# A change to a kernel

A Trainium2 kernel in raw Bass. Each change is traced through the code before it is run; then its result is given, and at the end why.

## The inputs

From the reference program:

~~~python
D_MODEL = 1024
BATCH = 1
SEQ = 256
DEPTH = 2
MIX_WIDTH = D_MODEL
A_HEADS = 8
A_HEAD_DIM = 64
IDX_HEADS = 8
IDX_DIM = 64
TOPK_MAX = 256
Q_BLOCK = 128
B_HEADS = 4
B_KEY_DIM = 64
B_VAL_DIM = 128
GATE_RANK = 16
GATE_TAU = 16.0
CHUNK = 64
D_FF = 2816
N_EXPERTS = 8
TOP_K_EXPERTS = 2
MOE_BLOCK = 256
N_DENSE = (DEPTH + 1) // 2
N_MOE = DEPTH // 2
DN_ALPHA = (2 * DEPTH) ** 0.25
DN_BETA = (8 * DEPTH) ** -0.25
NORM_EPS = 1e-5
A_Q_W = A_HEADS * A_HEAD_DIM
A_K_W = A_HEAD_DIM
A_V_W = A_HEAD_DIM
I_Q_W = IDX_HEADS * IDX_DIM
I_K_W = IDX_DIM
I_W_W = IDX_HEADS
B_Q_W = B_HEADS * B_KEY_DIM
B_K_W = B_HEADS * B_KEY_DIM
B_V_W = B_HEADS * B_VAL_DIM
B_G_W = B_HEADS * B_VAL_DIM
B_A_W = GATE_RANK
SEG_WIDTHS = (A_Q_W, A_K_W, A_V_W, I_Q_W, I_K_W, I_W_W, B_Q_W, B_K_W, B_V_W, B_G_W, B_A_W)
VALUE_SEGS = (2, 8)
PROJ_WIDTH = A_Q_W + A_K_W + A_V_W + I_Q_W + I_K_W + I_W_W + B_Q_W + B_K_W + B_V_W + B_G_W + B_A_W
kernel_name = 'hybrid_dsa_gla_deepnorm_moe'
def setup_inputs(seed: int = 0) -> dict:
    key = jax.random.key(seed)
    ks = jax.random.split(key, 20)
    f32 = jnp.float32
    nrm = lambda k, shape: jax.random.normal(k, shape, f32)
    col_scale = jnp.concatenate([
        jnp.full((w,), DN_BETA if i in VALUE_SEGS else 1.0, f32) for i, w in enumerate(SEG_WIDTHS)])
    return {
        'x': nrm(ks[0], (BATCH, SEQ, D_MODEL)),
        'c': nrm(ks[1], (BATCH, D_MODEL)),
        'w_in': nrm(ks[2], (DEPTH, D_MODEL, PROJ_WIDTH)) * (D_MODEL ** -0.5) * col_scale,
        'w_a2': nrm(ks[3], (DEPTH, GATE_RANK, B_HEADS * B_KEY_DIM)) * (GATE_RANK ** -0.5),
        'b_a': 0.1 * nrm(ks[4], (DEPTH, B_HEADS * B_KEY_DIM)),
        'gla_norm_g': 1.0 + 0.1 * nrm(ks[5], (DEPTH, B_VAL_DIM)),
        'w_out': nrm(ks[6], (DEPTH, MIX_WIDTH, D_MODEL)) * (MIX_WIDTH ** -0.5) * DN_BETA,
        'w_mod': nrm(ks[7], (DEPTH, D_MODEL, 6 * D_MODEL)) * (D_MODEL ** -0.5) * 0.1,
        'b_mod': 0.01 * nrm(ks[8], (DEPTH, 6 * D_MODEL)),
        'ln_g': 1.0 + 0.1 * nrm(ks[9], (DEPTH, 2, D_MODEL)),
        'ln_b': 0.02 * nrm(ks[10], (DEPTH, 2, D_MODEL)),
        'ffn_w_gate': nrm(ks[11], (N_DENSE, D_MODEL, D_FF)) * (D_MODEL ** -0.5),
        'ffn_w_up': nrm(ks[12], (N_DENSE, D_MODEL, D_FF)) * (D_MODEL ** -0.5),
        'ffn_w_down': nrm(ks[13], (N_DENSE, D_FF, D_MODEL)) * (D_FF ** -0.5) * DN_BETA,
        'w_router': nrm(ks[14], (N_MOE, D_MODEL, N_EXPERTS)) * (D_MODEL ** -0.5),
        'b_router': 0.01 * nrm(ks[15], (N_MOE, N_EXPERTS)),
        'moe_w_gate': nrm(ks[16], (N_MOE, N_EXPERTS, D_MODEL, D_FF)) * (D_MODEL ** -0.5),
        'moe_w_up': nrm(ks[17], (N_MOE, N_EXPERTS, D_MODEL, D_FF)) * (D_MODEL ** -0.5),
        'moe_w_down': nrm(ks[18], (N_MOE, N_EXPERTS, D_FF, D_MODEL)) * (D_FF ** -0.5) * DN_BETA,
    }
def setup_inputs(seed=0):
    import zlib
    import numpy as np
    out = dict(_drawn_inputs(seed))
    spreads = {}
    factors = {'b_a': 4.067, 'b_mod': 2.701, 'b_router': 21.744}
    for name, (base, spread) in spreads.items():
        noise = np.random.default_rng([zlib.crc32(name.encode()), seed]).standard_normal(out[name].shape)
        drawn = base * np.exp(spread * noise) if base else spread * noise
        out[name] = __import__('jax').numpy.asarray(drawn.astype(out[name].dtype))
    for name, factor in factors.items():
        out[name] = (out[name] * factor).astype(out[name].dtype)
    return out
~~~

## The kernel

This version passes the check below. Parts that the changes do not touch are left out, as marked.

~~~python
from contextlib import ExitStack
import concourse.bass as bass
from concourse import mybir
F32 = mybir.dt.float32
F32R = mybir.dt.float32r
I32 = mybir.dt.int32
ALU = mybir.AluOpType
ACT = mybir.ActivationFunctionType
AX = mybir.AxisListType
P = 128
D = 1024
KT = D // P
T = 256
TT = T // P
# ... lines 15 to 21 left out
FC = 256
# ... lines 23 to 54 left out
FIRST_MOD = 2
GATES = {2: 0, 9: 1, 10: 2, 11: 3}
MOD_ROWS = [(m + FIRST_MOD, l, a, k) for m, (l, a) in enumerate(MODS) for k in range(KT)]
# ... lines 58 to 63 stand in the diff
ROW_BUF = (YC + YC + YC + HF + YC + HF + HF + [X0 + i for i in range(8)] + HF
           + (HF + YC) * 10
           + YC + HF + YC + HF + HF + [X0 + i for i in range(4)] + HF)
# ... lines 67 to 70 left out
def hybrid_decoder(nc, x, c, w_in, w_a2, b_a, gla_norm_g, w_out, w_mod, b_mod, ln_g, ln_b,
                   ffn_w_gate, ffn_w_up, ffn_w_down, w_router, b_router,
                   moe_w_gate, moe_w_up, moe_w_down, out):
    ctx = ExitStack()
    with ctx:
        top = [16640]
        def place(name, shape, dt=F32, at=None):
            size = 4
            for n in shape[1:]:
                size *= n
            size = (size + 31) // 32 * 32
            if at is None:
                at = top[0]
                top[0] += size
            return nc.alloc_sbuf_tensor_at(name, shape, dt, offset=at)
        def sem(name):
            return ctx.enter_context(nc.semaphore(name))
        x_sb = place("x_sb", [P, TT, D])
        hT_H = place("hT_H", [P, KT, T], F32R)
        hT_L = place("hT_L", [P, KT, T], F32R)
        hfull_at = top[0]
        hfull = place("hfull", [P, KT, T])
        ycat_at = top[0]
        ycat = place("ycat", [P, TT, D])
        rows_at = top[0]
        g_row = place("g_row", [P, D])
        lng_row = place("lng_row", [P, D])
        lnb_row = place("lnb_row", [P, D])
# ... lines 99 to 101 left out
        hid = place("hid", [P, 2, FC])
        silu_g = place("silu_g", [P, 2, FC])
# ... lines 104 to 113 left out
        stage = place("stage", [P, P])
        stage2 = place("stage2", [P, P])
        ln_cols = place("ln_cols", [P, 64])
        cols = place("cols", [P, P])
# ... lines 118 to 123 stand in the diff
        rstd = place("rstd", [P, TT])
        shift_n = place("shift_n", [P, TT])
        iw = place("iw", [P, TT, 8])
# ... lines 127 to 136 left out
        raw_g0 = place("raw_g0", [P, KT, FC])
        raw_u0 = place("raw_u0", [P, KT, FC])
        gu_H0 = place("gu_H0", [P, KT, 2 * FC], F32R)
        gu_L0 = place("gu_L0", [P, KT, 2 * FC], F32R)
        over = top[0]
        raw_g1 = place("raw_g1", [P, KT, FC])
        raw_u1 = place("raw_u1", [P, KT, FC])
        raw_d0 = place("raw_d0", [P, 2, D])
        raw_d1 = place("raw_d1", [P, 2, D])
        d_H = place("d_H", [P, 2, D], F32R)
        d_L = place("d_L", [P, 2, D], F32R)
# ... lines 148 to 153 stand in the diff
        aqT = place("aqT", [P, 4, T])
        iqT = place("iqT", [P, 4, T])
        akP = place("akP", [P, 2, T])
# ... lines 157 to 196 left out
        mod_first = place("mod_first", [P, KT, 2 * D], at=over)
# ... lines 198 to 210 left out
        assert over + 80 * 1024 <= end
# ... lines 212 to 219 left out
        xH0 = place("xH0", [P, D], F32R, at=rows_at)
        xH1 = place("xH1", [P, D], F32R, at=rows_at + 4096)
        xL0 = place("xL0", [P, D], F32R, at=rows_at + 8192)
        xL1 = place("xL1", [P, D], F32R, at=hfull_at + 4096)
        xH, xL = [xH0, xH1], [xL0, xL1]
        XB, XB_ORDER = ((4, 5), (6, 3)), ((0, 0), (1, 0), (1, 1), (0, 1))
        yH = place("yH", [P, D], F32R, at=hfull_at)
        yL = place("yL", [P, D], F32R, at=spare_at + 4096)
        def half(tokens, i):
            return tokens[:, 4 * i:4 * i + 4, :].rearrange("p a b -> p (a b)").rearrange("p (k n) -> p k n", k=KT)
        xgH = [half(hT_H, i) for i in range(2)]
        xgL = [half(hT_L, i) for i in range(2)]
# ... lines 232 to 238 stand in the diff
            f_guH f_guL f_gu f_silu f_hid f_t f_tH f_tL f_dH f_dL f_d
# ... lines 240 to 249 stand in the diff
            n = ROWS_DENSE + sum(ROWS_AT_STEP[:q])
            return range(n, n + ROWS_AT_STEP[q])
        def row_landed(n):
# ... lines 253 to 258 stand in the diff
            return nc.tensor.matmul(out_ap, aL, bH, start=False, stop=last)
        def unit_parts(l, u):
            if u >= NIN:
# ... lines 262 to 277 left out
                total += 16 if n >= 0 and down else 32
            return total
        def slot_width(q):
# ... lines 281 to 290 stand in the diff
                    m, l, a, k = MOD_ROWS[n]
                    mix = int(n >= ROWS_MIX1)
                    before = row_before(n)
                    if before is not None:
                        sp.wait_ge(s["row_rd"], before + 1)
                    if n == 0:
                        sp.wait_ge(s["mod_ps"], 1)
# ... lines 298 to 303 left out
                    if n == ROWS_DENSE:
                        sp.wait_ge(s["hT_L"], 4)
                        sp.wait_ge(s["f_gu"], 2)
                        sp.wait_ge(s["x_ln"], 2)
                    if n == ROWS_MIX1:
                        sp.wait_ge(s["x_ln"], 4)
                    sp.dma_start(mod_row[mix][ROW_BUF[n]][:], w_mod[l, k * P:(k + 1) * P, a * D:(a + 1) * D])\
                        .then_inc(row_ld[ROW_BUF[n]], 16)
            def unit_load(l, u):
                if u >= 4:
                    sp.wait_ge(s["proj"], l * NU + u - 3)
                elif l:
                    if u < 2:
                        sp.wait_ge(s["f_guL"], 2 * (STEPS - 2))
                    elif u == 2:
                        sp.wait_ge(s["f_gu"], 2 * (STEPS - 1))
# ... lines 320 to 331 left out
            def dense_gu(q):
                if q == 0:
                    sp.wait_ge(s["yT_L"], 4)
# ... lines 335 to 347 stand in the diff
            for q in range(STEPS):
                if 1 <= q < STEPS - 1:
                    dense_gu(q + 1)
                if q >= 2:
                    sp.wait_ge(s["f_dL"], 2 * (q - 1))
                sp.dma_start(raw_d[q % 2][:], ffn_w_down[0, q * FC:(q + 1) * FC, :].rearrange("(k p) f -> p k f", p=P))\
                    .then_inc(f_ld["d"][q % 2], 16)
# ... lines 355 to 402 left out
            for t in range(TT):
                sp.wait_ge(s["x_ln"], 7 + t)
                sp.dma_start(out[0, t * P:(t + 1) * P, :], x_sb[:, t, :]).then_inc(s["stored"], 16)
            sp.wait_ge(s["stored"], 16 * TT)
        @block.gpsimd
        def _(pool):
            n = [0]
            def link(ins):
                n[0] += 1
                ins.then_inc(s["pool_chain"], 1)
# ... lines 413 to 419 stand in the diff
            link(pool.memset(ident[:], 0.0))
            link(pool.affine_select(out=ident[:], in_=ident[:], compare_op=ALU.not_equal, fill=1.0, base=0,
# ... lines 422 to 435 left out
            pool.memset(half_neg[:], -0.5).then_inc(s["const"], 1)
            pool.memset(tick[:, 0:1], 0.0).then_inc(s["m_used"], FREE)
            link(pool.memset(stage2[:], 0.0))
            pool.dma_start(stage2[0:32, :], ln_g.rearrange("l s (j p) -> (l s j) p", p=P)).then_inc(s["stage2_ld"], 16)
            pool.dma_start(stage2[32:64, :], ln_b.rearrange("l s (j p) -> (l s j) p", p=P)).then_inc(s["stage2_ld"], 16)
            def load_rows(ph):
                l, k = ph // 2, ph % 2
                pool.dma_start(lng_row[:], ln_g[l, k:k + 1, :].broadcast_to([P, D])).then_inc(s["rows_ld"], 16)
                pool.dma_start(lnb_row[:], ln_b[l, k:k + 1, :].broadcast_to([P, D])).then_inc(s["rows_ld"], 16)
            def norm_power(ph):
                for t in range(TT):
                    pool.wait_ge(s["mv"], ph * TT + t + 1)
                    link(pool.tensor_scalar(veps[:, t:t + 1], mv[:, t, 1:2], EPS, None, ALU.add))
                    link(pool.tensor_tensor(rstd[:, t:t + 1], veps[:, t:t + 1], half_neg[:, 0:1], ALU.pow))
                    pool.tensor_scalar(shift_n[:, t:t + 1], mv[:, t, 0:1], rstd[:, t:t + 1], -1.0, ALU.mult, ALU.mult)\
                        .then_inc(s["rstd"], 1)
            def gate_bias(l, a, row):
                pool.dma_start(row[:], b_mod[l:l + 1, a * D:(a + 1) * D].broadcast_to([P, D])).then_inc(s["brow_ld"], 16)
            def mixer(l):
                link(pool.memset(wa2[:], 0.0))
                pool.dma_start(wa2[0:RANK, :], w_a2[l]).then_inc(s["wa2_ld"], 16)
                pool.memset(baT[:], 0.0).then_inc(s["pads"], 1)
                for part in (qfP, qxP, ikP):
                    pool.memset(part[:], 0.0)
                pool.memset(akP[:], 0.0).then_inc(s["pads"], 1)
                if l:
                    pool.wait_ge(s["x_ln"], 4)
                load_rows(2 * l)
                pool.dma_start(gnorm[:], gla_norm_g[l:l + 1, :].broadcast_to([P, B_DV])).then_inc(s["gn_ld"], 16)
                for t in range(TT):
# ... lines 466 to 473 stand in the diff
            pool.wait_ge(s["x_ln"], 2)
            load_rows(1)
# ... lines 476 to 478 left out
            pool.wait_ge(s["mod_ps"], 10)
            gate_bias(1, 5, gate3_row)
            norm_power(2)
            pool.wait_ge(s["x_ln"], 6)
            pool.wait_ge(s["xsplitL"], 2)
            pool.memset(ycat[:], 0.0).then_inc(s["m_acc"], 4)
# ... lines 485 to 488 left out
        def _(act):
            A = nc.scalar.activation
            n = [0]
            def link(ins):
# ... lines 493 to 500 stand in the diff
                    act.wait_ge(s["proj"], l * NU + u - 2)
                elif l:
                    act.wait_ge(s["f_gu"], 2 * (STEPS - 1))
                dst, src = u_high[(u - PLAIN) % 3], u_raw[u % 4]
                if u in (U_IKW, U_AK):
                    A(dst[:, :, 0:P].rearrange("p k (r c) -> p k r c", r=2),
                      src[:, :, 64:P].unsqueeze(2).broadcast_to([P, KT, 2, 64]), ACT.Copy).then_inc(s["wH"], 1)
                else:
                    A(dst[:], src[:], ACT.Copy).then_inc(s["wH"], 1)
            def evacuate(l, u):
# ... lines 511 to 513 left out
                if u in (U_IQ0, U_IQ1):
                    v = u - U_IQ0
                    last = A(iqT[:, 2 * v:2 * v + 2, :], two, ACT.Copy, scale=SQ)
                elif u in (U_AQ0, U_AQ1):
                    v = u - U_AQ0
                    last = A(aqT[:, 2 * v:2 * v + 2, :], two, ACT.Copy, scale=SQ)
                elif u in (U_IKW, U_AK):
                    act.wait_ge(s["pads"], 2 * l + 2)
# ... lines 522 to 532 left out
                elif u == U_BA:
                    act.wait_ge(s["pads"], 2 * l + 1)
# ... lines 535 to 542 left out
            def high_of_tokens(ph):
                for h in range(2):
                    act.wait_ge(s["hfull"], ph * KT + 4 * h + 4)
                    A(hT_H[:, 4 * h:4 * h + 4, :], hfull[:, 4 * h:4 * h + 4, :], ACT.Copy).then_inc(s["hT_H"], 1)
# ... lines 547 to 575 left out
            def prob_copy(l, g):
                act.wait_ge(s["pt_ps"], l * NG + g + 1)
                dst = pT0[:, 4 * g:4 * g + 4, :] if g < 2 else pT1[:, 4 * (g - 2):4 * (g - 2) + 4, :]
                A(dst, bank[PT_BANK[g]][:].rearrange("p (a b) -> p a b", a=4), ACT.Copy).then_inc(s["pt_sb"], 1)
            def mixer(l):
# ... lines 581 to 604 left out
                A(at_sb[:, 2, :], bank[2][:], ACT.Copy).then_inc(s["at_sb"], 1)
# ... lines 606 to 630 left out
                act.wait_ge(s["row_rd"], 72 if l else 12)
# ... lines 632 to 634 left out
                for i, b in enumerate(YT_BANK):
                    act.wait_ge(s["yT_ps"], 4 * l + i + 1)
                    k = 2 * YT_PAIR[i]
                    A(hT_H[:, k:k + 2, :], bank[b][:].rearrange("p (a t) -> p a t", a=2), ACT.Copy).then_inc(s["yT_H"], 1)
                conv_unit(l, NIN + 3)
            mixer(0)
            def dense_conv_gu(q):
                b = (q + 1) % 2
                if q == 1:
# ... lines 644 to 652 stand in the diff
                if q + 1 < STEPS:
                    dense_conv_gu(q + 1)
                if q < STEPS:
                    act.wait_ge(s["f_gu"], 2 * q + 1)
                    if q >= 1:
                        act.wait_ge(s["f_hid"], 2 * q - 1)
                    A(silu_g[:, 0, :], bank[0][:, 0:FC], ACT.Silu).then_inc(s["f_silu"], 1)
                if q >= 1:
                    act.wait_ge(f_ld["d"][(q - 1) % 2], 16 * ((q - 1) // 2 + 1))
                    for j in range(2):
                        if q >= 2:
                            act.wait_ge(s["f_d"], 4 * (q - 1))
                        A(d_H[:, j, :], raw_d[(q - 1) % 2][:, j, :], ACT.Copy).then_inc(s["f_dH"], 1)
# ... lines 666 to 668 left out
                    A(hidT_H[:, 1], bank[7][:, 0:256].rearrange("p (a t) -> p a t", a=2), ACT.Copy).then_inc(s["f_tH"], 1)
                if q < STEPS:
                    act.wait_ge(s["f_gu"], 2 * q + 2)
                    if q >= 1:
                        act.wait_ge(s["f_hid"], 2 * q)
                    A(silu_g[:, 1, :], bank[1][:, 0:FC], ACT.Silu).then_inc(s["f_silu"], 1)
# ... lines 675 to 677 left out
                    A(hidT_H[:, 0], bank[4][:, 0:256].rearrange("p (a t) -> p a t", a=2), ACT.Copy).then_inc(s["f_tH"], 1)
            mixer(1)
            def high(pr, n, w=WMAX, ends=False):
# ... lines 681 to 684 left out
                A(high_w[g % NHIGH][:, :, 0:w], raw_w[g % NRAW][:, :, 0:w], ACT.Copy).then_inc(s["m_high"], 1)
            def silu_chunk(pr, par, cc):
                E, w = pr * 2 + par, CHUNK_W[cc % 3] // 2
                act.wait_ge(s["m_used"], pr * PER_PAIR + (FIRST + par * PER_EXPERT + GU_AT[cc] + KT if cc else KT) + FREE)
                if not isinstance(E, int) or E or cc:
                    act.wait_ge(s["m_t"], E * 6 + 2 * cc)
                for h in range(2):
                    A(he[:, h * w:(h + 1) * w], bank[h][:, 0:w], ACT.Silu).then_inc(s["m_silu"], 1)
# ... lines 693 to 705 left out
            def expert_rows(E, pr, n):
                act.wait_ge(s["m_used"], pr * PER_PAIR + FIRST + n + FREE)
                for h in range(2):
                    A(yH[:, h * 512:h * 512 + 512], bank[4 + h][:], ACT.Copy).then_inc(s["m_yH"], 1)
            def slots_of_tokens(E):
                act.wait_ge(s["m_st"], E + 1)
                A(one_S[:], bank[7][:, 0:T], ACT.Copy).then_inc(s["m_S"], 1)
# ... lines 713 to 717 left out
            for i, (t, h) in enumerate(XB_ORDER):
                act.wait_ge(s["xb_ps"], i + 1)
                if t:
                    act.wait_ge(s["x_ln"], 6)
                A(xH[t][:, h * 512:(h + 1) * 512], bank[XB[t][h]][:], ACT.Copy).then_inc(s["xsplit"], 1)
            act.wait_ge(s["lg8"], 1)
            A(v2[:, 3, :], v2[:, 2, :], ACT.Exp).then_inc(s["expd"], 1)
            for r in range(4):
# ... lines 726 to 734 stand in the diff
                for q in range(PER_EXPERT):
                    if q == 0:
                        expert_rows(E, pr, par * PER_EXPERT)
                    if q == 2:
                        slots_of_tokens(E)
                    if q == GU_AT[1] + KT:
                        silu_chunk(pr, par, 1)
                    if q == GU_AT[2]:
                        high_hidden(pr, par, 1)
                    if q == GU_AT[2] + KT:
                        silu_chunk(pr, par, 2)
# ... lines 746 to 751 left out
                    if q == GU_AT[3] + KT:
                        silu_chunk(pr, par, 3)
# ... lines 754 to 768 left out
        def _(pe):
            mm = nc.tensor.matmul
            def transposed_tokens(src, signal):
                for b in range(4):
                    for i in range(2):
                        for t in range(TT):
                            kt = 2 * b + i
                            last = nc.tensor.transpose(bank[b][:, i * T + t * P:i * T + (t + 1) * P],
                                                       src[:, t, kt * P:(kt + 1) * P], ident[:])
                    last.then_inc(s[signal], 1)
            def gate_sum(m, banks):
                for h, b in enumerate(banks):
# ... lines 781 to 800 stand in the diff
                    pe.wait_ge(w_ld[u % 4], unit_landed(l, u))
                    w = W_IN_UNITS[u][1]
                    for ct in range((w + P - 1) // P):
                        cc = slice(ct * P, min((ct + 1) * P, w))
                        for kt in range(KT):
                            if u == 0:
                                pe.wait_ge(s["hfull"], 2 * l * KT + kt + 1)
                            last = mm(b[0:min(w, P), ct * T:(ct + 1) * T], u_raw[u % 4][:, kt, cc], hfull[:, kt, :],
# ... lines 809 to 813 left out
                if u == PLAIN:
                    pe.wait_ge(s["hT_L"], 4 * l + 2)
# ... lines 816 to 868 left out
            def mixer(l):
# ... lines 870 to 875 left out
                pe.wait_ge(s["wa2_ld"], 16 * (l + 1))
# ... lines 877 to 941 left out
                for i in range(4):
                    if i % 2 == 0:
                        pe.wait_ge(s["ycat"], 2 * l + 1 + i // 2)
                    mixed_transposes(i)
                pe.wait_ge(s["row_rd"], 72 if l else 8)
# ... lines 947 to 951 left out
                for i in (2, 3):
                    project_out(l, i, range(4, 8))
                    project_out(l, i, range(0, 4))
                    if l == 0:
                        m = i + 1
                        pe.wait_ge(s["row_rd"], (m - 1) * KT)
                        sum_chunk(mod_acc[m % 2], bank[3 * (i - 2)][:, 0:KT]).then_inc(s["mod_ps"], 1)
                    elif i == 2:
                        pe.wait_ge(s["row_rd"], len(MOD_ROWS))
# ... lines 961 to 980 left out
            def gate_up_plain(t):
                for i, (k, raw) in enumerate((("g", raw_g), ("u", raw_u))):
                    pe.wait_ge(f_ld[k][1], 16)
                    for kt in range(KT):
                        if t == 0 and i == 0:
                            pe.wait_ge(s["hfull"], KT + max(kt + 1, 2))
# ... lines 987 to 989 left out
            for q in range(STEPS + 1):
                p = q - 1
                if q == 0:
                    gate_up_plain(0).then_inc(s["f_gu"], 1)
                elif q < STEPS:
                    if q == 1:
                        pe.wait_ge(s["hT_L"], 4)
                    pe.wait_ge(s["f_guL"], 2 * q)
                    pe.wait_ge(s["f_hid"], 2 * p + 1)
                    gate_up(bank[0], lambda k: hT_H[:, k, 0:P], lambda k: hT_L[:, k, 0:P], (q + 1) % 2).then_inc(s["f_gu"], 1)
# ... lines 1000 to 1004 left out
                if q == 0:
                    gate_up_plain(1).then_inc(s["f_gu"], 1)
                elif q < STEPS:
                    gate_up(bank[1], lambda k: hT_H[:, k, P:T], lambda k: hT_L[:, k, P:T], (q + 1) % 2).then_inc(s["f_gu"], 1)
                else:
                    pe.wait_ge(s["row_rd"], ROWS_MIX1)
# ... lines 1011 to 1017 left out
                if q < STEPS:
                    pe.wait_ge(s["f_hid"], 2 * q + 1)
                    if q in MOD_AT_STEP:
                        m = MOD_AT_STEP[q]
                        pe.wait_ge(s["row_rd"], (m - 1) * KT)
                        pe.wait_ge(s["f_tL"], 2 * q)
                        sum_chunk(mod_acc[m % 2], bank[4][:, T:T + KT]).then_inc(s["mod_ps"], 1)
# ... lines 1025 to 1027 left out
            pe.wait_ge(s["modT"], 11)
            transposed_tokens(ycat, "xT_ps")
            pe.wait_ge(s["small_ld"], 32)
            for kt in range(KT):
                pe.wait_ge(s["hfull"], 3 * KT + kt + 1)
# ... lines 1033 to 1157 left out
        def _(dve):
            V = nc.vector
            n = [0]
            def link(ins):
# ... lines 1162 to 1187 stand in the diff
            last.then_inc(s["modT"], 1)
            dve.wait_ge(s["modT"], 1)
            def gate_apply(m, banks, row):
                dve.wait_ge(s["mod_ps"], m)
                dve.wait_ge(s["brow_ld"], 16 * (GATES[m] + 1))
                for h, b in enumerate(banks):
                    cc = slice(h * 512, (h + 1) * 512)
                    last = V.scalar_tensor_tensor(out=row[:, cc], in0=bank[b][:], scalar=1.0, in1=row[:, cc],
                                                  op0=ALU.add, op1=ALU.add)
                last.then_inc(s["modT"], 1)
            def modulate(ph):
                base = 48 * (ph // 2) + 24 * (ph % 2)
                for kt in range(KT):
                    if ph == 0:
                        scale, shift = modT[:, base + 8 + kt:base + 9 + kt], modT[:, base + kt:base + kt + 1]
                    else:
                        scale, shift = ln_mod[:, ph - 1, 0, kt:kt + 1], ln_mod[:, ph - 1, 1, kt:kt + 1]
                    dve.wait_ge(s["xT_ps"], 4 * ph + kt // 2 + 1)
                    V.tensor_scalar(hfull[:, kt, :], bank[kt // 2][:, (kt % 2) * T:(kt % 2 + 1) * T], scale, shift,
                                    ALU.mult, ALU.add).then_inc(s["hfull"], 1)
# ... lines 1208 to 1213 left out
            def low_of_tokens(ph):
                for h in range(2):
                    k = slice(4 * h, 4 * h + 4)
                    dve.wait_ge(s["hT_H"], 2 * ph + h + 1)
                    V.tensor_tensor(hT_L[:, k, :], hfull[:, k, :], hT_H[:, k, :].bitcast(F32), ALU.subtract)\
                        .then_inc(s["hT_L"], 1)
            def condition_rows(rows):
                for n in rows:
                    m, l, a, k = MOD_ROWS[n]
                    row, acc = mod_row[int(n >= ROWS_MIX1)][ROW_BUF[n]], mod_acc[m % 2][:]
                    dve.wait_ge(row_ld[ROW_BUF[n]], row_landed(n))
                    if n:
                        dve.wait_ge(s["row_rd"], n)
                    if k == 0:
                        if m >= 4:
                            dve.wait_ge(s["mod_ps"], m - 2)
# ... lines 1230 to 1233 left out
                    last.then_inc(s["row_rd"], 1)
            def low_unit(l, u):
# ... lines 1236 to 1241 left out
                else:
                    V.tensor_tensor(L[:], src[:], H[:].bitcast(F32), ALU.subtract).then_inc(s["wL"], 1)
            def layer_norm(ph, terms):
                dve.wait_ge(s["modT"], (2, 9, 10, 11)[ph])
                dve.wait_ge(s["rows_ld"], 32 * (ph + 1))
# ... lines 1247 to 1256 left out
                if ph < 3:
                    if ph == 0:
                        dve.wait_ge(s["mod_ps"], 4)
                        conditioning(0, 4, bank[3][:, 0:KT]).then_inc(s["modT"], 1)
                        dve.wait_ge(s["modT"], 4)
# ... lines 1262 to 1267 left out
            def norm_out(ph, ts=range(TT)):
                for t in ts:
                    dve.wait_ge(s["x_n"], TT * ph + t + 1)
                    link(V.tensor_tensor(x_sb[:, t, :], ycat[:, t, :], lng_row[:], ALU.mult))
                    V.tensor_tensor(x_sb[:, t, :], x_sb[:, t, :], lnb_row[:], ALU.add).then_inc(s["x_ln"], 1)
# ... lines 1273 to 1295 left out
            def decay(l):
# ... lines 1297 to 1310 left out
                V.tensor_tensor(dec0[:].rearrange("p a (j b) -> p (a j) b", b=BLK), blocks,
                                mid.broadcast_to([P, 2 * T // BLK, BLK]), ALU.subtract).then_inc(s["decay"], 1)
# ... lines 1313 to 1319 left out
            def decay_products(l):
                dve.wait_ge(s["evac"], l * NIN + U_BK + 1)
                dve.wait_ge(s["pads"], 2 * l + 2)
# ... lines 1323 to 1346 left out
            def masked(l):
                for tb in range(2):
                    dve.wait_ge(s["at_ps"], 3 * l + tb + 1)
                    V.tensor_tensor(at_sb[:, tb, :].rearrange("p (h t) -> p h t", h=4),
                                    bank[6 + tb][:].rearrange("p (h t) -> p h t", h=4),
                                    upper_eq[:].unsqueeze(1).broadcast_to([P, 4, P]), ALU.mult).then_inc(s["at_msk"], 1)
# ... lines 1353 to 1365 left out
            def mixer(l):
# ... lines 1367 to 1371 left out
                if l == 0:
                    dve.wait_ge(s["stageT"], 2)
# ... lines 1374 to 1409 left out
                last.then_inc(s["ycat"], 1)
                low_unit(l, NIN + 1)
                attended(l, 1, 1).then_inc(s["ycat"], 1)
                for i, b in enumerate(YT_BANK):
                    dve.wait_ge(s["yT_H"], 4 * l + i + 1)
                    k = slice(2 * YT_PAIR[i], 2 * YT_PAIR[i] + 2)
                    V.tensor_tensor(hT_L[:, k, :], bank[b][:].rearrange("p (a t) -> p a t", a=2),
                                    hT_H[:, k, :].bitcast(F32), ALU.subtract).then_inc(s["yT_L"], 1)
# ... lines 1418 to 1422 left out
                if l == 0:
                    dve.wait_ge(s["mod_ps"], 3)
                    conditioning(0, 3, bank[0][:, 0:KT]).then_inc(s["modT"], 1)
                else:
                    gate_apply(11, (0, 3), gate3_row)
                def terms(t):
                    for h in range(2):
                        dve.wait_ge(s["proj"], l * NU + NIN + 3 + h)
                        cc = slice(h * 512, (h + 1) * 512)
                        last = V.tensor_tensor(ycat[:, t, cc], bank[4 + 2 * t + h][:], g_row[:, cc], ALU.mult)
                    link(last)
                layer_norm(ph, terms)
# ... lines 1435 to 1444 stand in the diff
                if q + 1 < STEPS:
                    dense_low_gu(q + 1)
                if q < STEPS:
# ... lines 1448 to 1450 left out
                    V.tensor_tensor(hid[:, 0, :], silu_g[:, 0, :], bank[0][:, FC:2 * FC], ALU.mult).then_inc(s["f_hid"], 1)
                if q == 0:
                    norm_out(0)
                if q >= 1:
                    for j in range(2):
                        dve.wait_ge(s["f_dH"], 2 * p + j + 1)
                        V.tensor_tensor(d_L[:, j, :], raw_d[p % 2][:, j, :], d_H[:, j, :].bitcast(F32), ALU.subtract)\
                            .then_inc(s["f_dL"], 1)
                    dve.wait_ge(s["f_tH"], 2 * p + 2)
                    V.tensor_tensor(hidT_L[:, 1], bank[7][:, 0:256].rearrange("p (a t) -> p a t", a=2),
                                    hidT_H[:, 1].bitcast(F32), ALU.subtract).then_inc(s["f_tL"], 1)
                if q == STEPS:
                    gate_apply(9, (0, 1), g_row)
                if q < STEPS:
# ... lines 1465 to 1467 left out
                    V.tensor_tensor(hid[:, 1, :], silu_g[:, 1, :], bank[1][:, FC:2 * FC], ALU.mult).then_inc(s["f_hid"], 1)
                    condition_rows(step_rows(q))
                    dve.wait_ge(s["f_tH"], 2 * q + 1)
                    if q in MOD_AT_STEP:
                        conditioning(*MODS[MOD_AT_STEP[q] - FIRST_MOD], bank[4][:, T:T + KT]).then_inc(s["modT"], 1)
                    V.tensor_tensor(hidT_L[:, 0], bank[4][:, 0:256].rearrange("p (a t) -> p a t", a=2),
                                    hidT_H[:, 0].bitcast(F32), ALU.subtract).then_inc(s["f_tL"], 1)
# ... lines 1475 to 1484 left out
            dve.wait_ge(s["small_ld"], 32)
# ... lines 1486 to 1503 left out
            V.tensor_tensor(sel[:], oh1[:], oh2[:], ALU.add).then_inc(s["sel"], 1)
            V.tensor_tensor(v2[:, 2, :], v2[:, 1, :], v2[:, 0, :], ALU.subtract).then_inc(s["lg8"], 1)
            def low(pr, n, w=WMAX):
                g = FIRST + n
                dve.wait_ge(s["m_high"], pr * PER_PAIR + g + 1)
                V.tensor_tensor(low_w[g % NRAW][:, :, 0:w], raw_w[g % NRAW][:, :, 0:w], high_w[g % NHIGH][:, :, 0:w].bitcast(F32),
                                ALU.subtract).then_inc(s["m_low"], 1)
# ... lines 1511 to 1552 left out
            def hidden_chunk(pr, par, cc):
                E, w = pr * 2 + par, CHUNK_W[cc % 3] // 2
                for h in range(2):
                    dve.wait_ge(s["m_silu"], E * 6 + 2 * cc + h + 1)
                    a = he[:, h * w:(h + 1) * w]
                    V.tensor_tensor(a, a, bank[2 + h][:, 0:w], ALU.mult).then_inc(s["m_hid"], 1)
            def low_hidden(pr, par, cc):
                E, nt = pr * 2 + par, TILES[cc % 3]
                for h in range(2):
                    dve.wait_ge(s["m_tH"], E * 6 + 2 * cc + h + 1)
                    n = min(4, nt - 4 * h)
                    V.tensor_tensor(heT_L[:, 4 * h:4 * h + n, :], bank[6 + h][:, 0:n * P].rearrange("p (a t) -> p a t", a=n),
                                    heT_H[:, 4 * h:4 * h + n, :].bitcast(F32), ALU.subtract).then_inc(s["m_tL"], 1)
            def expert_rows(E):
                for h in range(2):
                    dve.wait_ge(s["m_yH"], E * 2 + (h + 1))
                    cc = slice(h * 512, (h + 1) * 512)
                    V.tensor_tensor(yL[:, cc], bank[4 + h][:], yH[:, cc].bitcast(F32), ALU.subtract).then_inc(s["m_yL"], 1)
            def accumulate(E, quarters, banks):
                for i, b in zip(quarters, banks):
                    t, h = i // 2, i % 2
                    a = ycat[:, t, h * 512:(h + 1) * 512]
                    dve.wait_ge(s["m_sc"], E * 4 + (i + 1))
                    if i == 0:
                        dve.wait_ge(s["m_acc"], E * 4 + 4)
                    V.scalar_tensor_tensor(out=a, in0=bank[b][:], scalar=gate_tab[:, t, bass.ds(E, 1)],
# ... lines 1579 to 1587 stand in the diff
                for q in range(PER_EXPERT):
                    if q == 0:
                        one_hot(E, "m_oS")
# ... lines 1591 to 1594 left out
                    if q == GU_AT[1] + KT:
                        hidden_chunk(pr, par, 1)
# ... lines 1597 to 1602 left out
                    if q == GU_AT[2] + KT:
                        hidden_chunk(pr, par, 2)
# ... lines 1605 to 1650 left out
~~~

## The check

Each version is built for the chip and then run in the instruction-level simulator with its race detector on. The run must end, and the outputs must be finite and agree with the reference within bounds. A version can fail by a data race, a semaphore race, a deadlock, NaN or inf, wrong values, a read of memory that it has not written, or a refusal by the build. The simulator fills memory that was never written with NaN and refuses most reads of bytes that still belong to an earlier tile.

## Change 1, to the kernel above

~~~diff
--- before.py
+++ after.py
@@ -58,6 +58,8 @@
 ROWS_DENSE, ROWS_MIX1 = 24, 64
 ROWS_AT_STEP = (0, 5, 5, 5, 5, 4, 4, 4, 4, 4, 0)
 MOD_AT_STEP = {3: 5, 5: 6, 6: 7, 8: 8}
+FIRST_ROWS = [(1, k) for k in range(4)] + [(a, k + 4 * a) for k in range(4) for a in (1, 0)] + [(0, k) for k in range(4, 8)]
+X_AFTER = (9, 11)
 HF0, HF1, YC0, YC1, X0 = range(5)
 NROWBUF = X0 + 8
 HF, YC = [HF0, HF1], [YC0, YC1]
@@ -118,6 +120,7 @@
         modT = place("modT", [P, DEPTH * 48])
         ln_mod = place("ln_mod", [P, 3, 2, KT], at=stage_at)
         c_act = place("c_act", [P, KT])
+        c_col = place("c_col", [P, KT])
         stats = place("stats", [P, TT, 2, 6])
         mv = place("mv", [P, TT, 2])
         veps = place("veps", [P, TT])
@@ -148,6 +151,7 @@
         gu_H1 = place("gu_H1", [P, KT, 2 * FC], F32R)
         gu_L1 = place("gu_L1", [P, KT, 2 * FC], F32R)
         end = top[0]
+        gu_in1 = nc.alloc_sbuf_tensor_at("gu_in1", [P, KT, 2 * FC], F32, offset=end - KT * 2 * FC * 4)
         raw_g, raw_u, raw_d = [raw_g0, raw_g1], [raw_u0, raw_u1], [raw_d0, raw_d1]
         gu_H, gu_L = [gu_H0, gu_H1], [gu_L0, gu_L1]
         top[0] = over
@@ -232,7 +236,7 @@
         gate3_row = mod_acc[0]
         bank = [ctx.enter_context(nc.psum_tensor(f"bank{i}", [P, 512], F32)) for i in range(8)]
         s = {}
-        for name in """const x_ld stage_ld stage2_ld small_ld rows_ld wa2_ld pads stageT cols_rd cact mod_sum row_rd mod_ps modT x_ln xT_ps hfull hT_H hT_L
+        for name in """const c_ld x_ld stage_ld stage2_ld small_ld rows_ld wa2_ld pads stageT cols_rd cact mod_sum row_rd mod_ps modT x_ln xT_ps hfull hT_H hT_L
             brow_ld gn_ld wH wL proj evac idx_ps relu idxacc dve_chain act_chain pool_chain z_ps az decay
             qe ke kx_e kfac_rd gla_in at_ps at_sb at_msk o_ps ssq rms lg_ps lg_sb nmax pexp pt_ps pt_sb pv_ps ycat
             yT_ps yT_H yT_L mv rstd x_n ln_cols stored
@@ -240,10 +244,10 @@
             rt_ps lg8 expd sel rank_ps npass counts lg_rd xb_ps xsplit xsplitL G xg_ps xg
             m_high m_low m_used m_silu m_hid m_t m_tH m_tL m_oS m_st m_S m_sc m_acc m_yH m_yL m_end""".split():
             s[name] = sem("s_" + name)
-        mod_ld = [sem(f"s_mod_ld{i}") for i in range(KT)]
+        mod_ld = [sem(f"s_mod_ld{i}") for i in range(len(FIRST_ROWS))]
         row_ld = [sem(f"s_row_ld{i}") for i in range(NROWBUF)]
         w_ld = [sem(f"s_w_ld{i}") for i in range(4)]
-        f_ld = {k: [sem(f"s_f_ld_{k}{i}") for i in range(2)] for k in "gud"}
+        f_ld = {k: [sem(f"s_f_ld_{k}{i}") for i in range(3)] for k in "gud"}
         m_ld = [sem(f"s_m_ld{i}") for i in range(NRAW)]
         block = ctx.enter_context(nc.Block())
         def step_rows(q):
@@ -253,6 +257,11 @@
             return 16 * sum(ROW_BUF[i] == ROW_BUF[n] for i in range(n + 1))
         def row_before(n):
             return max((i for i in range(n) if ROW_BUF[i] == ROW_BUF[n]), default=None)
+        def gate_up_in(q):
+            if q == 2:
+                return gu_in1[:, :, 0:FC], gu_in1[:, :, FC:2 * FC]
+            b = (q + 1) % 2
+            return raw_g[b][:], raw_u[b][:]
         def mm3(out_ap, aH, aL, bH, bL, first, last):
             nc.tensor.matmul(out_ap, aH, bH, start=first, stop=False)
             nc.tensor.matmul(out_ap, aH, bL, start=False, stop=False)
@@ -281,10 +290,12 @@
             return CHUNK_W[2] if GU_AT[2] <= q < GU_AT[2] + KT else WMAX
         @block.sync
         def _(sp):
-            for k in range(KT):
-                sp.dma_start(mod_first[:, k, :], w_mod[0, k * P:(k + 1) * P, 0:2 * D]).then_inc(mod_ld[k], 16)
-                if k >= KT - TT:
-                    t = k - (KT - TT)
+            for i, (a, k) in enumerate(FIRST_ROWS):
+                sp.dma_start(mod_first[:, k, a * D:(a + 1) * D], w_mod[0, k * P:(k + 1) * P, a * D:(a + 1) * D]).then_inc(mod_ld[i], 16)
+                if i == 0:
+                    sp.dma_start(c_col[:], c.rearrange("a (j p) -> p (a j)", p=P), allow_slow_non_contiguous=True).then_inc(s["c_ld"], 16)
+                if i in X_AFTER:
+                    t = X_AFTER.index(i)
                     sp.dma_start(x_sb[:, t, :], x[0, t * P:(t + 1) * P, :]).then_inc(s["x_ld"], 16)
             def load_mod_rows(*rows):
                 for n in rows:
@@ -335,13 +346,14 @@
                 elif q == 1:
                     sp.wait_ge(s["proj"], NU)
                 elif q == 2:
-                    sp.wait_ge(s["f_gu"], 2)
+                    sp.wait_ge(s["row_rd"], 22)
                 else:
                     sp.wait_ge(s["f_guL"], 2 * (q - 2))
                 b = (q + 1) % 2
                 f = slice(q * FC, (q + 1) * FC)
-                sp.dma_start(raw_g[b][:], ffn_w_gate[0, :, f].rearrange("(k p) f -> p k f", p=P)).then_inc(f_ld["g"][b], 16)
-                sp.dma_start(raw_u[b][:], ffn_w_up[0, :, f].rearrange("(k p) f -> p k f", p=P)).then_inc(f_ld["u"][b], 16)
+                g_in, u_in = gate_up_in(q)
+                sp.dma_start(g_in, ffn_w_gate[0, :, f].rearrange("(k p) f -> p k f", p=P)).then_inc(f_ld["g"][2 if q == 2 else b], 16)
+                sp.dma_start(u_in, ffn_w_up[0, :, f].rearrange("(k p) f -> p k f", p=P)).then_inc(f_ld["u"][2 if q == 2 else b], 16)
             load_mod_rows(*range(14, ROWS_DENSE))
             dense_gu(0)
             dense_gu(1)
@@ -413,7 +425,6 @@
                 pool.wait_ge(s["pool_chain"], n[0])
             link(pool.memset(stage[:], 0.0))
             pool.dma_start(stage[0:96, :], b_mod.rearrange("l (j p) -> (l j) p", p=P)).then_inc(s["stage_ld"], 16)
-            pool.dma_start(stage[96:104, :], c.rearrange("a (j p) -> (a j) p", p=P)).then_inc(s["stage_ld"], 16)
             pool.dma_start(stage[104:108, :], b_a.rearrange("l (j p) -> (l j) p", p=P)).then_inc(s["stage_ld"], 16)
             pool.dma_start(wr[:], w_router[0].rearrange("(k p) e -> p k e", p=P)).then_inc(s["small_ld"], 16)
             pool.dma_start(br_row[:], b_router[0:1, :].broadcast_to([P, NE])).then_inc(s["small_ld"], 16)
@@ -466,8 +477,8 @@
                     pool.wait_ge(s["ssq"], l * TT + t + 1)
                     link(pool.tensor_scalar(rms[:, t, :], ssq[:, t, :], 1.0 / B_DV, EPS, ALU.mult, ALU.add))
                     pool.tensor_tensor(rms[:, t, :], rms[:, t, :], half_neg[:, 4:8], ALU.pow).then_inc(s["rms"], 1)
+            pool.wait_ge(s["mod_sum"], 2)
             gate_bias(0, 2, g_row)
-            pool.wait_ge(s["mod_sum"], 1)
             mixer(0)
             norm_power(0)
             gate_bias(0, 5, g_row)
@@ -493,8 +504,8 @@
                 n[0] += 1
                 ins.then_inc(s["act_chain"], 1)
                 act.wait_ge(s["act_chain"], n[0])
-            act.wait_ge(s["cols_rd"], 1)
-            A(c_act[:], cols[:, 96:104], ACT.Silu).then_inc(s["cact"], 1)
+            act.wait_ge(s["c_ld"], 16)
+            A(c_act[:], c_col[:], ACT.Silu).then_inc(s["cact"], 1)
             def conv_unit(l, u):
                 act.wait_ge(w_ld[u % 4], unit_landed(l, u))
                 if u >= PLAIN + 3:
@@ -644,9 +655,9 @@
                     act.wait_ge(s["proj"], NU)
                 else:
                     act.wait_ge(s["f_gu"], 2 * (q - 1))
-                for i, (k, raw) in enumerate((("g", raw_g), ("u", raw_u))):
-                    act.wait_ge(f_ld[k][b], 16 * (q // 2 + 1))
-                    A(gu_H[b][:, :, i * FC:(i + 1) * FC], raw[b][:], ACT.Copy).then_inc(s["f_guH"], 1)
+                for i, k in enumerate("gu"):
+                    act.wait_ge(f_ld[k][2 if q == 2 else b], 16 if q == 2 else 16 * (q // 2 + q % 2))
+                    A(gu_H[b][:, :, i * FC:(i + 1) * FC], gate_up_in(q)[i], ACT.Copy).then_inc(s["f_guH"], 1)
             normalise(0)
             high_of_tokens(1)
             for q in range(STEPS + 1):
@@ -726,9 +737,9 @@
                 gathered(0, r, 6 if r % 2 == 0 else 4)
             for k in range(3, 8):
                 high(0, k - FIRST)
-            silu_chunk(0, 0, 0)
             for k in range(3):
                 high(0, k)
+            silu_chunk(0, 0, 0)
             high_hidden(0, 0, 0)
             def act_expert(pr, par, final, ends):
                 E = pr * 2 + par
@@ -781,20 +792,21 @@
                     last = mm(bank[b][:], ones[:, 0:P], mod_acc[m % 2][:, h * 512:(h + 1) * 512], start=True, stop=True)
                 last.then_inc(s["mod_ps"], 1)
             pe.wait_ge(s["const"], 1)
-            pe.wait_ge(s["stage_ld"], 48)
+            pe.wait_ge(s["stage_ld"], 32)
             nc.tensor.transpose(bank[7][:, 0:P], stage[:], ident[:]).then_inc(s["stageT"], 1)
-            pe.wait_ge(s["cact"], 1)
-            pe.wait_ge(s["x_ld"], 32)
-            transposed_tokens(x_sb, "xT_ps")
             def sum_chunk(acc, o):
                 for k in range(KT):
                     last = mm(o[:, k:k + 1], acc[:, k * P:(k + 1) * P], ones[:, 0:1], start=True, stop=True)
                 return last
             pe.wait_ge(s["mod_sum"], 1)
-            sum_chunk(ycat[:, 0, :], bank[6][:, 0:KT])
-            sum_chunk(ycat[:, 1, :], bank[6][:, KT:2 * KT]).then_inc(s["mod_ps"], 1)
+            sum_chunk(ycat[:, 1, :], bank[6][:, KT:2 * KT])
+            pe.wait_ge(s["cols_rd"], 1)
             pe.wait_ge(s["stage2_ld"], 32)
             nc.tensor.transpose(bank[7][:, 0:P], stage2[:], ident[:]).then_inc(s["stageT"], 1)
+            pe.wait_ge(s["x_ld"], 32)
+            transposed_tokens(x_sb, "xT_ps")
+            pe.wait_ge(s["mod_sum"], 2)
+            sum_chunk(ycat[:, 0, :], bank[6][:, 0:KT]).then_inc(s["mod_ps"], 1)
             def project(l, u):
                 b = bank[4 + u % 2]
                 if u < PLAIN:
@@ -1162,26 +1174,31 @@
                 n[0] += 1
                 ins.then_inc(s["dve_chain"], 1)
                 dve.wait_ge(s["dve_chain"], n[0])
-            dve.wait_ge(s["stageT"], 1)
-            V.tensor_copy(cols[:], bank[7][:, 0:P]).then_inc(s["cols_rd"], 1)
-            dve.wait_ge(s["cols_rd"], 1)
             def conditioning(l, a, o):
                 c0 = 48 * l + 8 * a
                 return V.scalar_tensor_tensor(out=modT[:, c0:c0 + 8], in0=o, scalar=0.0 if a % 3 == 0 else 1.0,
                                               in1=cols[:, c0:c0 + 8], op0=ALU.add, op1=ALU.add)
             dve.wait_ge(s["cact"], 1)
-            for k in range(KT):
-                dve.wait_ge(mod_ld[k], 16)
-                for a in range(2):
-                    w, acc = mod_first[:, k, a * D:(a + 1) * D], ycat[:, a, :]
-                    if k == 0:
-                        last = V.tensor_scalar(acc, w, c_act[:, 0:1], None, ALU.mult)
-                    else:
-                        last = V.scalar_tensor_tensor(out=acc, in0=w, scalar=c_act[:, k:k + 1], in1=acc,
-                                                      op0=ALU.mult, op1=ALU.add)
-                if k < KT - 1:
-                    link(last)
-            last.then_inc(s["mod_sum"], 1)
+            before = [0, 0]
+            for i, (a, k) in enumerate(FIRST_ROWS):
+                dve.wait_ge(mod_ld[i], 16)
+                w, acc = mod_first[:, k, a * D:(a + 1) * D], ycat[:, a, :]
+                if k == 0:
+                    last = V.tensor_scalar(acc, w, c_act[:, 0:1], None, ALU.mult)
+                else:
+                    dve.wait_ge(s["dve_chain"], before[a])
+                    last = V.scalar_tensor_tensor(out=acc, in0=w, scalar=c_act[:, k:k + 1], in1=acc,
+                                                  op0=ALU.mult, op1=ALU.add)
+                if k == KT - 1:
+                    last.then_inc(s["mod_sum"], 1)
+                else:
+                    last.then_inc(s["dve_chain"], 1)
+                    n[0] += 1
+                    before[a] = n[0]
+                if i == 8:
+                    dve.wait_ge(s["stageT"], 1)
+                    V.tensor_copy(cols[:], bank[7][:, 0:P]).then_inc(s["cols_rd"], 1)
+            dve.wait_ge(s["cols_rd"], 1)
             dve.wait_ge(s["mod_ps"], 1)
             for a in range(2):
                 last = conditioning(0, a, bank[6][:, a * KT:(a + 1) * KT])
@@ -1435,10 +1452,10 @@
             mixer(0)
             def dense_low_gu(q):
                 b = (q + 1) % 2
-                for i, raw in enumerate((raw_g, raw_u)):
+                for i in range(2):
                     cc = slice(i * FC, (i + 1) * FC)
                     dve.wait_ge(s["f_guH"], 2 * q + i - 1)
-                    V.tensor_tensor(gu_L[b][:, :, cc], raw[b][:], gu_H[b][:, :, cc].bitcast(F32), ALU.subtract)\
+                    V.tensor_tensor(gu_L[b][:, :, cc], gate_up_in(q)[i], gu_H[b][:, :, cc].bitcast(F32), ALU.subtract)\
                         .then_inc(s["f_guL"], 1)
             for q in range(STEPS + 1):
                 p = q - 1
@@ -1579,9 +1596,9 @@
                                            in1=a, op0=ALU.mult, op1=ALU.add).then_inc(s["m_acc"], 1)
             for k in range(3, 8):
                 low(0, k - FIRST)
-            hidden_chunk(0, 0, 0)
             for k in range(3):
                 low(0, k)
+            hidden_chunk(0, 0, 0)
             low_hidden(0, 0, 0)
             def dve_expert(pr, par, final, ends):
                 E = pr * 2 + par
~~~

### Trace

1. Hunks in order.
   - `FIRST_ROWS`, `X_AFTER`: load order of 16 half rows.
   - `c_col` adds 32 bytes; `gu_in1` is an F32 name at `end - 16384`.
   - `c_ld` is added, `mod_ld` goes from 8 to 16, and `f_ld` from 2 to 3 per key.
   - `gate_up_in(q)` selects `gu_in1` for q=2.
   - SP: split loads of `mod_first`, `c` into `c_col`, and `x` after i=9 and i=11. `dense_gu(2)` waits `row_rd` 22 instead of `f_gu` 2 and signals `f_ld[..][2]`.
   - Pool: `c` leaves `stage`, and `gate_bias(0, 2, g_row)` follows `mod_sum` 2.
   - ACT: `c_act` comes from `c_col`; dense conversion waits change; `silu_chunk(0,0,0)` goes after three `high`.
   - PE: start order over banks 7, 6, 7, 0-3, 6.
   - DVE: new accumulation loop, `cols` copy at i==8, `gate_up_in` in the low parts, `hidden_chunk` after three `low`.

2. Row order. `FIRST_ROWS` expands to i=0..3: (1,0)..(1,3); 4:(1,4); 5:(0,0); 6:(1,5); 7:(0,1); 8:(1,6); 9:(0,2); 10:(1,7); 11:(0,3); 12..15: (0,4)..(0,7). That is 16 pairs, each once, each with its own semaphore. SP and DVE slice `mod_first[:, k, a * D:(a + 1) * D]` alike. `x_ld` reaches 32 from two DMAs, and PE waits for the full 32.

3. Is the accumulation ordered on DVE? The chain values run n=1..5 for i=0..4. i=5 (k=0) overwrites with `tensor_scalar` and makes 6. i=6 waits 5 and makes 7; i=7 waits 6 and makes 8; i=8 waits 7 and makes 9; i=9 waits 8 and makes 10. i=10 waits 9 and signals `mod_sum` 1. i=11 waits 10, and i=15 waits 14, then signals `mod_sum` 2. Each wait names the previous write of the same half of `ycat`. Could i=6's wait for 5 be met by i=5's increment instead of i=4's? The Trainium skill gives the VectorE queue as strict FIFO, and `hfull` is already counted that way. After the loop `n[0]` is 14, which matches the semaphore, so a later `link` waits 15.

4. Column of `c`. Source `c.rearrange("a (j p) -> p (a j)")` gives [128, 8] with element (p, j) = c[j*128+p], the value that transposing stage rows 96..103 gave. Its last dimension is strided, which the skill lowers to one descriptor per element: 1024 elements over 16 engines is 64 each, far from 65,535. ACT waits `c_ld` 16, the only DMA on it. `stage` rows 96..103 keep the memset zero, so nothing unwritten enters the transpose. Two stage DMAs remain: `stage_ld` 32.

5. PE start. The `stage` transpose writes bank 7; DVE reads it after `stageT` 1, at i==8. PE then waits `mod_sum` 1 (i=10), sums `ycat[:, 1]` into bank 6 columns 8..15, waits `cols_rd` 1, and only then overwrites bank 7 with `stage2`. Does DVE's wait at i==8 form a cycle? PE's first transpose needs only const and stage, so it does not. `mod_ps` 1 sits on the last sum of `ycat[:, 0]`; matmuls complete in order, so the unsignalled earlier sum is covered. Each column is a single `start=True` matmul, so cleared bits in bank 6 lose no data. DVE reads bank 6 after `mod_ps` 1 and `cols` after `cols_rd` 1.

6. Reuse of `mod_first`. Pool's memsets for the mixer sit behind `mod_sum` 2. Both increments are needed for 2, so both chains have finished reading. Row loads into `YC` wait `mod_ps` 1. ACT evacuations follow projections that PE issues after its own `mod_sum` 2 wait. The moved `g_row` load still precedes its consumer, which counts `brow_ld`.

7. Address of `gu_in1`. From `over`: raw_g1, raw_u1, raw_d0, raw_d1, d_H, d_L are 8192 bytes each = 49152; gu_H1 and gu_L1 are 16384 each, so `end` = over+81920. `gu_in1` is over+65536..81920, exactly gu_L1. `mod_first` is 65536 bytes and ends where it begins. `c_col` shifts everything by 32 bytes; the final total against the limit cannot be formed from the printed lines.

8. Is that range free when the DMA for q=2 is issued? SP has already waited `yT_L` 4 and `proj` NU in `dense_gu(0)` and `dense_gu(1)`, so layer 0's projections are complete, and the mixer buffers feed them. The row buffers X0..X0+7 hold rows 14..21 in `ROW_BUF`; `row_rd` 22 is reached only when row 21 has been read. Their placement is left out, but that count covers all eight. `f_gu` 2 protected raw_g1, which q=2 no longer writes. The neighbour behind the removed wait is the raw_d1 load at q=1, and it has the same `proj` NU and `row_rd` 22. Rows from `ROWS_DENSE` wait `f_gu` 2 themselves.

9. Can `row_rd` 22 be reached? Rows up to 23 are loaded before `dense_gu(0)`, and PE itself waits `row_rd` 24 in layer 0. No cycle appears.

10. Later writers. q=4 loads raw_g1 after `f_guL` 4. That count needs conversion q=2, which waited `f_gu` 2, so the plain reads of raw_g1 are over. q=3 loads raw_g0 after `f_guL` 2, when q=1 is converted.

11. Counts on `f_ld`. Formula 16*(q//2 + q%2): q=1 gives 16 on b=0; q=3 gives 32; q=4 gives 32 on b=1 (q=0 and q=4); q=5 gives 48; q=10 gives 80 on b=1, where q=0,4,6,8,10 make five loads. q=2 uses index 2 and 16. `gate_up_plain` waits 16 on index 1, from q=0.

12. In-place low part. For q=2, DVE computes gu_L1[cc] = gu_in1[cc] - gu_H1[cc], the same bytes element for element. ACT has read half i before `f_guH` reaches 2q+i-1 = 3 and 4. While half 0 is overwritten ACT may read half 1, a disjoint range. Two-input VectorE runs have no split-half mode, so exact overlap is harmless. PE reads after `f_guL` 4. Operands are SBUF fp32 and legal.

13. Semaphore total. The named list has 104 entries; with 16+12+4+9 and NRAW it stays below the 256 on the core, of which some are reserved.

14. MoE prologue. ACT now does `high` for g=FIRST..FIRST+2 before `silu_chunk(0,0,0)`, and DVE the matching `low` before `hidden_chunk`. Could a slot wait inside `high` need a weight that PE uses only after the hidden chunk? With FIRST=8, g=10 needs g=10-NHIGH used. With three or more slots that is at most g=7, which PE uses before the silu. With two it would close a cycle. NHIGH and the waits of `high` are left out, so no failure follows. `low` waits only for `m_high`, in the same order as before, and data paths are unchanged.

15. Weighing. No race or wrong count appears in the printed lines. The riskiest new access is the early DMA into `gu_in1`, closed by `sp.wait_ge(s["row_rd"], 22)` behind `proj` NU. The remaining doubt is the hidden slot count of the MoE prologue and hidden placements. The forecast is a pass.

Verdict before the run: it passes the check (chance of passing: 80 in 100).

### Result

The version passed the check. It also gave the right result on a Trainium2 chip.

## Why change 1 passed

A near version failed with a semaphore race:

~~~text
SemaphoreRace: PE (I-4975) waits for semaphore $237 s_f_ld_g1 >= 16, which can be met by SP (I-317) (incremented it to 16) and also by SP (I-324) (incremented it to 32): on hardware the wait may pass after either.
~~~

From that version to this one:

~~~diff
--- before.py
+++ after.py
@@ -248,5 +248,5 @@
         row_ld = [sem(f"s_row_ld{i}") for i in range(NROWBUF)]
         w_ld = [sem(f"s_w_ld{i}") for i in range(4)]
-        f_ld = {k: [sem(f"s_f_ld_{k}{i}") for i in range(2)] for k in "gud"}
+        f_ld = {k: [sem(f"s_f_ld_{k}{i}") for i in range(3)] for k in "gud"}
         m_ld = [sem(f"s_m_ld{i}") for i in range(NRAW)]
         block = ctx.enter_context(nc.Block())
@@ -353,6 +353,6 @@
                 f = slice(q * FC, (q + 1) * FC)
                 g_in, u_in = gate_up_in(q)
-                sp.dma_start(g_in, ffn_w_gate[0, :, f].rearrange("(k p) f -> p k f", p=P)).then_inc(f_ld["g"][b], 16)
-                sp.dma_start(u_in, ffn_w_up[0, :, f].rearrange("(k p) f -> p k f", p=P)).then_inc(f_ld["u"][b], 16)
+                sp.dma_start(g_in, ffn_w_gate[0, :, f].rearrange("(k p) f -> p k f", p=P)).then_inc(f_ld["g"][2 if q == 2 else b], 16)
+                sp.dma_start(u_in, ffn_w_up[0, :, f].rearrange("(k p) f -> p k f", p=P)).then_inc(f_ld["u"][2 if q == 2 else b], 16)
             load_mod_rows(*range(14, ROWS_DENSE))
             dense_gu(0)
@@ -657,5 +657,5 @@
                     act.wait_ge(s["f_gu"], 2 * (q - 1))
                 for i, k in enumerate("gu"):
-                    act.wait_ge(f_ld[k][b], 16 * (q // 2 + 1))
+                    act.wait_ge(f_ld[k][2 if q == 2 else b], 16 if q == 2 else 16 * (q // 2 + q % 2))
                     A(gu_H[b][:, :, i * FC:(i + 1) * FC], gate_up_in(q)[i], ACT.Copy).then_inc(s["f_guH"], 1)
             normalise(0)
~~~

The riskiest point is which semaphore the early q=2 weight load signals. `sp.wait_ge(s["f_gu"], 2)` is replaced by `sp.wait_ge(s["row_rd"], 22)`, so that load can be in flight before PE passes its waits in `gate_up_plain`, `pe.wait_ge(f_ld[k][1], 16)`.

In the near version q=2 has b = 1, so its DMAs signalled the same semaphores as the q=0 DMAs. The message says so: `s_f_ld_g1 >= 16` can be met by SP I-317 or by SP I-324. Those are likely the q=0 and q=2 gate loads. The Trainium skill's DMA page states the rule too: two DMAs in flight that share a semaphore can fill each other's count, so each slot in flight needs its own.

Here `[2 if q == 2 else b]` with `range(3)` gives q=2 a semaphore of its own. ACT waits there for 16, and its index-1 counts skip q=2 through `16 * (q // 2 + q % 2)`. The next increment on index 1 is q=4. It stands behind `f_guL` 4, which needs the q=2 conversion, which waited `f_gu` 2, so both plain PE passes are over.

The old `f_gu` wait gave this order as well as guarding `raw_g1`. The data of q=2 goes to `gu_in1`, the bytes of `gu_L1`.

The trace in hindsight. Steps 10 and 11 decided it: the q=4 load lies behind the plain reads, and q=2 "uses index 2 and 16". The trace never asked whether two DMAs could meet PE's wait. Step 8 credits the removed `f_gu` wait only with protecting `raw_g1`, though it also ordered increments on the shared semaphore.

Step 7 has false words: "`c_col` shifts everything by 32 bytes". Only buffers placed after it, or at an offset taken after it such as `over` or `end`, move; `x_sb` and `hT_H` come earlier.

Step 14 rests on the unprinted `NHIGH` and waits of `high`; step 8 on unprinted placements. The pass settles that the MoE prologue does not deadlock and that the space suffices.

To carry over. When a DMA is issued earlier by weakening the wait before it, check its completion semaphore as well as its destination: if an earlier load on that semaphore may still be awaited by its own count alone and the early load is not ordered after that load's completion either, the early load needs its own and every later count on the old one must be recomputed, or the wait must take the full total of both loads.
